# A change to a kernel

A Trainium2 kernel in Tile. Each change is traced through the code before it is run; then its result is given, and at the end why.

## The inputs

From the reference program:

~~~python
D_MODEL = 2048
BATCH = 1
SEQ = 256
DEPTH = 2
GRID_W = 64
N_MEM = 256
EPS = 1e-6
SSM_GROUP = 16
SSM_STATE = 64
SSM_GROUPS = 48
SSM_WIDTH = SSM_GROUPS * SSM_GROUP
DN_HEADS = 6
DN_HEAD_DIM = 128
DN_WIDTH = DN_HEADS * DN_HEAD_DIM
DN_CONV = 5
DN_CHUNK = 64
ATT_HEADS = 8
ATT_KV_HEADS = 2
ATT_HEAD_DIM = 128
ATT_WIDTH = ATT_HEADS * ATT_HEAD_DIM
ATT_KV_WIDTH = ATT_KV_HEADS * ATT_HEAD_DIM
ATT_BLOCK = 128
ROPE_THETA = 10000.0
MEM_HEADS = 4
MEM_HEAD_DIM = 128
MEM_WIDTH = MEM_HEADS * MEM_HEAD_DIM
N_BRANCH = 4
BRANCH_WIDTHS = (SSM_WIDTH, DN_WIDTH, ATT_WIDTH, MEM_WIDTH)
BRANCH_OFFSETS = (0, SSM_WIDTH, SSM_WIDTH + DN_WIDTH, SSM_WIDTH + DN_WIDTH + ATT_WIDTH)
BRANCH_TOTAL = SSM_WIDTH + DN_WIDTH + ATT_WIDTH + MEM_WIDTH
IN_SPLITS = (
    SSM_WIDTH, SSM_WIDTH,
    DN_WIDTH, DN_WIDTH, DN_WIDTH, 2 * DN_HEADS, 2 * DN_HEADS, DN_WIDTH,
    ATT_WIDTH, ATT_KV_WIDTH, ATT_KV_WIDTH, ATT_WIDTH,
    MEM_WIDTH, MEM_WIDTH,
    N_BRANCH * D_MODEL,
)
~~~

The reference program's inputs, by name, type and shape:

~~~text
x: float32 [1, 256, 2048]
mem: float32 [1, 256, 2048]
norm_g: float32 [2, 2048]
w_in: float32 [2, 2048, 16408]
ssm_a_re: float32 [2, 2, 48, 64]
ssm_a_im: float32 [2, 2, 48, 64]
ssm_log_step: float32 [2, 2, 48]
ssm_b_re: float32 [2, 2, 48, 64, 16]
ssm_b_im: float32 [2, 2, 48, 64, 16]
ssm_c_re: float32 [2, 2, 48, 16, 64]
ssm_c_im: float32 [2, 2, 48, 16, 64]
ssm_d: float32 [2, 768]
ssm_w_glu: float32 [2, 768, 768]
ssm_b_glu: float32 [2, 768]
dn_conv: float32 [2, 2304, 5]
dn_a_log: float32 [2, 2, 6]
dn_dt_bias: float32 [2, 2, 6]
dn_norm_g: float32 [2, 128]
attn_q_norm: float32 [2, 128]
attn_k_norm: float32 [2, 128]
mem_norm_g: float32 [2, 2048]
w_mem_kv: float32 [2, 2048, 1024]
w_branch: float32 [2, 3072, 2048]
w_out: float32 [2, 2048, 2048]
final_norm_g: float32 [2048]
~~~

## The kernel

This version passes the check below. Parts that the changes do not touch are left out, as marked.

~~~python
import math
from contextlib import ExitStack
import numpy as np
import concourse.bass as bass
import concourse.tile as tile
from concourse import mybir
F32 = mybir.dt.float32
F32R = mybir.dt.float32r
AF = mybir.ActivationFunctionType
ALU = mybir.AluOpType
AX = mybir.AxisListType
AP = bass.AP
PSUM = bass.MemoryType.PSUM
DRAM = bass.MemoryType.DRAM
D_MODEL = 2048
# ... lines 16 to 19 left out
G_SSM, N_SSM, P_SSM = 48, 64, 16
SSM_W = 768
DN_H = 6
# ... lines 23 to 25 left out
HD = 128
KT = D_MODEL // 128
NT = SEQ // 128
CW = 1024
# ... lines 30 to 51 left out
BR_W = {"A": 768, "B": 768, "C": 1024, "M": 512}
BR_IX = {"A": 0, "B": 1, "C": 2, "M": 3}
class Unit:
    def __init__(self, kind, name, src, nk, layer, idx=0, br=None):
        self.kind, self.name, self.src, self.nk = kind, name, src, nk
        self.layer, self.idx, self.br = layer, idx, br
# ... lines 58 to 64 stand in the diff
    def add(kind, name, src, n=1, **kw):
        w = {"T": 256, "N": 512, "D": 128}[kind]
        for i in range(n // w):
            U.append(Unit(kind, name, (src[0], src[1] + i * w), KT, layer, i, **kw))
# ... lines 69 to 79 left out
        elif w in ("d0", "d1", "d2"):
# ... lines 81 to 90 left out
        elif w in ("zm", "zc", "zb", "za"):
# ... lines 92 to 110 left out
    for layer in range(DEPTH):
# ... lines 112 to 133 left out
        def put(name, v, p0=0):
            o, n = SMALL[name]
            out[l, p0:p0 + v.shape[0], o:o + n] = v
# ... lines 137 to 141 left out
        cw = inp["dn_conv"][l].reshape(3, DN_H, HD, 5)
# ... lines 143 to 152 left out
        st = np.broadcast_to(inp["ssm_log_step"][l][:, None, :], (2, N_SSM, G_SSM)).reshape(128, G_SSM)
# ... lines 154 to 162 left out
    def put(name, v):
        o, n = CONSTS[name]
        out[:, o:o + n] = v
# ... lines 166 to 181 left out
    def put(self, *tiles):
        self.free += tiles
class Meter:
    def __init__(self, eng, load, name, per, fixed):
        self._e, self._load, self._name, self._per, self._fixed = eng, load, name, per, fixed
    def __getattr__(self, name):
# ... lines 188 to 192 left out
            return f(*args, **kw)
# ... lines 194 to 199 stand in the diff
        self.ready, self.count, self.acts = set(), {}, {}
        self.fibers, self.deferred, self.tick_no, self.rank = [], [], 0, 0
        self.load = {"V": 0.0, "S": 0.0}
        self.V = Meter(tc.nc.vector, self.load, "V", 1.04e-3, 0.06)
        self.S = Meter(tc.nc.scalar, self.load, "S", 0.84e-3, 0.19)
        self.G, self.PE = tc.nc.gpsimd, tc.nc.tensor
# ... lines 206 to 214 left out
        self.banks = Bank([self.psb.tile([128, 512], F32, name=f"bank{i}") for i in range(4)])
        self.scr = Bank([t(f"scr{i}", [128, 512]) for i in range(NSCR)])
        st = t("stat", [128, 4, 8])
        self.stat = Bank([st[:, i] for i in range(4)])
        self.xm = t("xm", [128, NT * D_MODEL])
        self.gt = t("gt", [128, 2, 512])
# ... lines 221 to 223 left out
        self.nss, self.mss = (k[:, i, 0:4, :].rearrange("p i t -> p t i") for i in range(2))
        (self.ns, self.nr), (self.ms, self.mr) = ((k[:, i, 4, :], k[:, i, 5, :]) for i in range(2))
        self.x1 = [self.dram.tile([SEQ, D_MODEL], F32, name=f"x{i}") for i in range(1, DEPTH)]
        self.oTd = {br: self.dram.tile([BR_W[br], SEQ], F32, name=f"oT{br}") for br in "ABCM"}
        self.gd = {br: self.dram.tile([4, 128, NT, 512], F32, name=f"gates{br}") for br in "AB"}
    def slot(self, tag, name, shape, dt=F32):
        return self.const.tile(shape, dt, tag=tag, name=name)
    def act_tiles(self, i, name):
        a = self.slot(f"act{i}0", name + "0", [128, 8, 2, 256], F32R)
        return [a[:, 0:4], a[:, 4:8]] + [self.slot(f"act{i}{j}", f"{name}{j}", [128, 4, 2, 256], F32R) for j in (2, 3)]
    def spawn(self, gen, rank=None):
        self.fibers.append([self.tick_no, gen, self.rank if rank is None else rank])
        self.fibers.sort(key=lambda f: f[2])
    def wait(self, key):
        while key not in self.ready:
            yield 1
    def take(self, bank, n):
        while len(bank.free) < n:
            yield 1
        out, bank.free = bank.free[:n], bank.free[n:]
        return out
    def get(self, bank):
        return (yield from self.take(bank, 1))[0]
# ... lines 247 to 249 left out
        out, bank.free = bank.free[:n], bank.free[n:]
        return out
    def tick(self):
        self.tick_no += 1
        for e in self.load:
# ... lines 255 to 261 stand in the diff
                break
# ... lines 263 to 268 left out
    def need(self, key):
        guard = 0
        while key not in self.ready:
            self.tick()
            guard += 1
            assert guard < 100000, f"never ready: {key}"
    def stream_setup(self):
        self.queue, self.units = [], []
        for layer in range(DEPTH):
# ... lines 278 to 297 left out
            lo = self.lop.tile([128, CW], F32R, tag="lo", name="lo")
# ... lines 299 to 302 left out
    def run_unit(self, u, act, nt=NT):
        nc = self.nc
        acc = self.psa.tile([128, 2, 512], F32, tag="acc", name="acc")
        k = 0
        for j in range(u.nch):
            n = u.ch0 + j
            self.pump_split(n + self.AHEAD)
            self.pump_raw(n + self.AHEAD + 2)
            hi, lo = self.split.pop(n)
# ... lines 312 to 319 stand in the diff
                    wh, wl = hi[:, c:c + 512], lo[:, c:c + 512]
                    for t in range(2):
                        xh, xl = act[k // 4][:, k % 4, 0, t * 128:(t + 1) * 128], act[k // 4][:, k % 4, 1, t * 128:(t + 1) * 128]
                        o = acc[:, t, :]
                        nc.tensor.matmul(o, xh, wh, start=fl["start"], stop=False)
                        nc.tensor.matmul(o, xh, wl, start=False, stop=False)
                        nc.tensor.matmul(o, xl, wh, start=False, stop=fl["stop"])
                else:
                    xh, xl = act[k // 4][:, k % 4, 0, :], act[k // 4][:, k % 4, 1, :]
                    for t in range(u.cols // 128):
                        wh, wl = hi[:, c + t * 128:c + (t + 1) * 128], lo[:, c + t * 128:c + (t + 1) * 128]
                        o = acc[:, t, 0:256]
                        nc.tensor.matmul(o, wh, xh, start=fl["start"], stop=False)
# ... lines 333 to 338 stand in the diff
        if scale is None:
            self.S.activation(out=hi, in_=src, func=AF.Copy)
            self.V.tensor_tensor(out=lo, in0=src, in1=hi.bitcast(F32), op=ALU.subtract)
# ... lines 342 to 345 left out
    def T(self, out, in_):
        p = in_.shape[0]
        self.nc.tensor.transpose(out=out, in_=in_, identity=self.ident[0:p, 0:p])
# ... lines 349 to 361 left out
    def sm(self, l, name):
        o, n = SMALL[name]
        return self.small_t[:, o:o + n]
# ... lines 365 to 370 left out
    def sum_squares(self, ss, tok, t, i):
        s = yield from self.get(self.scr)
        self.S.activation(out=s, in_=tok[:, t, i * 512:(i + 1) * 512], func=AF.Square, accum_out=ss[:, t, i:i + 1])
        self.scr.put(s)
    def norm_scale(self, tok, stats):
# ... lines 376 to 387 stand in the diff
                for t in range(NT):
                    self.T(bank[:, i * 256 + t * 128:i * 256 + (t + 1) * 128], tok[:, t, (k + i) * 128:(k + i + 1) * 128])
            for i in range(2):
                s = g if isinstance(g, float) else g[:, k + i:k + i + 1]
# ... lines 392 to 411 stand in the diff
        sc = yield from self.get(self.banks)
# ... lines 413 to 419 left out
        st = yield from self.get(self.stat)
        self.V.tensor_reduce(out=st[:, 0:2], in_=sc.rearrange("p (t k) -> p t k", t=2), axis=AX.X, op=ALU.max, negate=True)
# ... lines 422 to 431 left out
        self.V.reciprocal(out=st[:, 6:8], in_=st[:, 4:6])
# ... lines 433 to 457 left out
        self.S.activation(out=o[:, 0:256], in_=ob[:, 0:256], func=AF.Copy, scale=0.5)
# ... lines 459 to 462 left out
    def done(self, key):
        self.count[key] = self.count.get(key, 0) - 1
        if self.count[key] <= 0:
            self.ready.add(key)
    def expect(self, key, n):
        self.count[key] = n
    def mem_fiber(self, l):
        yield from self.wait(("mq", l))
# ... lines 471 to 479 left out
    def att_fiber(self, l):
        nc = self.nc
        V = self.V
        yield from self.wait(("akv", l))
# ... lines 484 to 500 left out
        for t in range(NT):
            for i, (c, w) in enumerate(((0, 512), (512, 512), (1024, 256))):
# ... lines 503 to 506 left out
                self.scr.put(s)
# ... lines 508 to 515 stand in the diff
        V.tensor_scalar(out=self.att_s, in0=self.att_r[:, :, 0:ATT_H], scalar1=HD ** -0.5, scalar2=None, op0=ALU.mult)
        for t in range(NT):
            for i, (c, w, g) in enumerate(((0, 512, 0), (512, 512, 0), (1024, 256, 1))):
# ... lines 519 to 557 left out
    def dn_setup(self):
# ... lines 559 to 561 left out
        self.UA = [t(f"UA{i}", [128, 2, 2, 384]) for i in range(2)]
        self.gcol = t("gcol", [128, NT, 128])
        self.dnst = [t(f"dnst{i}", [128, 16]) for i in range(2)]
        self.dng = t("dng", [128, 4])
        self.Rd = self.dram.tile([2, DN_H, 4, SEQ], F32, name="Rd")
# ... lines 567 to 578 stand in the diff
        S.activation(out=e[0:64, 0:256], in_=e[0:64, 0:256], func=AF.Exp, scale=-1.0)
        S.activation(out=e[0:64, 0:256], in_=e[0:64, 0:256], func=AF.Ln, bias=self.onec[0:64])
        S.activation(out=self.dng[0:64, 0:1], in_=self.sm(l, "a_log")[0:64], func=AF.Exp)
        V.tensor_scalar(out=gb[64:128, 0:256], in0=gb[64:128, 0:256], scalar1=1.0, scalar2=-0.5, op0=ALU.add, op1=ALU.mult)
        V.scalar_tensor_tensor(out=z[0:64, 0:256], in0=z[0:64, 0:256], scalar=0.0, in1=e[0:64, 0:256], op0=ALU.max, op1=ALU.add)
        V.tensor_scalar(out=z[0:64, 0:256], in0=z[0:64, 0:256], scalar1=self.dng[0:64, 0:1], scalar2=-1.0, op0=ALU.mult, op1=ALU.mult)
        yield 0
        one = e[:, 256:512]
        V.memset(one, 1.0)
        R = self.Rb.rearrange("p a b c -> p (a b) c")
        V.memset(R[0:64], 0.0)
        for a in range(4):
            w = 256 - 64 * a
            V.tensor_tensor_scan(out=R[0:6, a, 64 * a:256], data0=one[0:6, 0:w], data1=z[0:6, 64 * a:256],
                                 initial=0.0, op0=ALU.mult, op1=ALU.add)
            w = 64 * a + 64
            V.tensor_tensor_scan(out=R[32:38, a, 0:w][:, ::-1], data0=one[32:38, 0:w], data1=z[32:38, 0:w][:, ::-1],
                                 initial=0.0, op0=ALU.mult, op1=ALU.add)
        yield 0
        for a in range(4):
            V.tensor_copy(out=gb[0:64, 64 * a:64 * a + 64], in_=R[0:64, a, 64 * a:64 * a + 64])
        for d in range(2):
            nc.gpsimd.dma_start(out=self.Rd[d], in_=R[32 * d:32 * d + DN_H])
        V.tensor_scalar(out=self.dng[:, 1:2], in0=self.sm(l, "dn_g"), scalar1=-0.5, scalar2=None, op0=ALU.mult)
        self.scr.put(z)
        self.scr.put(e)
        yield 1
        bank = yield from self.get(self.banks)
        for t in range(NT):
            self.T(bank[:, t * 128:(t + 1) * 128], gb[:, t * 128:(t + 1) * 128])
        self.scr.put(gb)
        yield 1
        S.activation(out=self.gcol, in_=bank[:, 0:256].rearrange("p (t r) -> p t r", t=2), func=AF.Copy)
        self.banks.put(bank)
        self.ready.add(("dab", l))
# ... lines 614 to 626 stand in the diff
                d = q - 2
                a, b = max(0, -d), 256 - max(0, d)
                V.scalar_tensor_tensor(out=c[:, a:b], in0=x[:, a + d:b + d], scalar=w[:, q:q + 1], in1=c[:, a:b],
                                       op0=ALU.mult, op1=ALU.add)
# ... lines 631 to 652 stand in the diff
                vts = [k1[:, 1280 + 256 * i:1536 + 256 * i].rearrange("p (t d) -> p t d", t=2) for i in range(2)]
            for i in range(2):
                h = 2 * g + i
                st, vt, UA = self.dnst[i], vts[i], self.UA[i]
# ... lines 657 to 731 left out
            for i in range(2):
                for q in range(4):
                    nc.sync.dma_start(out=T1[i][32 * q:32 * q + 32, :, 32 * q:32 * q + 32],
# ... lines 735 to 798 stand in the diff
        yield 1
        bank = yield from self.get(self.banks)
# ... lines 801 to 816 stand in the diff
        bank = yield from self.get(self.banks)
        for t, terms in enumerate((((0, 0, 0), (1, 0, 2), (1, 1, 3)), ((0, 1, 0), (0, 2, 1), (1, 2, 3)))):
            for n, (d, b, x) in enumerate(terms):
# ... lines 820 to 823 left out
        V.tensor_scalar(out=st[:, 0:2], in0=st[:, 0:2], scalar1=4.0 * EPS * HD, scalar2=None, op0=ALU.mult)
        V.scalar_tensor_tensor(out=st[:, 12:14], in0=st[:, 12:14], scalar=1.0 / HD, in1=st[:, 0:2], op0=ALU.mult, op1=ALU.add)
        G.tensor_tensor(out=st[:, 12:14], in0=st[:, 12:14], in1=self.mhalf.to_broadcast([128, 2]), op=ALU.pow)
        yield 1
        on = w_
        for t in range(NT):
            S.activation(out=on[:, t * 128:(t + 1) * 128], in_=bank[:, t * 128:(t + 1) * 128], func=AF.Copy,
                         scale=st[:, 12 + t:13 + t])
        self.banks.put(bank)
        yield 1
        bank = yield from self.get(self.banks)
        for t in range(NT):
            self.T(bank[:, t * 128:(t + 1) * 128], on[:, t * 128:(t + 1) * 128])
        yield 1
        S.activation(out=on[:, 256:512], in_=bank[:, 0:256], func=AF.Copy, scale=self.dng[:, 1:2])
# ... lines 839 to 844 stand in the diff
        self.Ud = self.dram.tile([SSM_W, 8, 32], F32, name="Ud")
        self.Kd = self.dram.tile([12, 128, 352], F32, name="Kd")
        self.Wd = self.dram.tile([128, 2, G_SSM, 128], F32, name="Wd")
        self.Cd = self.dram.tile([12, 128, 2, 512], F32, name="Cd")
        self.Bd = self.dram.tile([12, 128, 2, 512], F32, name="Bd")
# ... lines 850 to 855 left out
    def evac_u(self, u, acc, l):
        for i in range(2):
            self.S.activation(out=self.gt[:, i, 0:256].rearrange("p (j c) -> p j c", j=8),
                              in_=acc[:, i, 0:256].rearrange("p (c j) -> p j c", j=8), func=AF.Copy)
        self.nc.scalar.dma_start(out=self.Ud[u.idx * 256:(u.idx + 1) * 256].rearrange("(m p) j c -> p m (j c)", p=128),
# ... lines 861 to 871 stand in the diff
        lam8 = self.lam8
        P, T1, T2, *PW = yield from self.take(self.scr, 5)
        E = lambda i: P[:, 48 * i:48 * i + 48]
# ... lines 875 to 877 left out
        tt = lambda o, a, b, op: V.tensor_tensor(out=o, in0=a, in1=b, op=op)
        S.activation(out=lst, in_=lst, func=AF.Exp)
# ... lines 880 to 882 left out
        S.activation(out=mag, in_=mag, func=AF.Exp)
        V.tensor_scalar(out=k, in0=th, scalar1=1.0 / (2.0 * math.pi), scalar2=12582912.0, op0=ALU.mult, op1=ALU.add)
        V.tensor_scalar(out=k, in0=k, scalar1=12582912.0, scalar2=None, op0=ALU.subtract)
# ... lines 886 to 888 left out
        for n, cc in enumerate((c1, c2, c3)):
            V.scalar_tensor_tensor(out=r, in0=k, scalar=-cc, in1=th if n == 0 else r, op0=ALU.mult, op1=ALU.add)
        V.tensor_scalar(out=r, in0=r, scalar1=-3.1415925, scalar2=3.1415925, op0=ALU.max, op1=ALU.min)
        S.activation(out=sh, in_=r, func=AF.Sin, scale=0.5)
        S.activation(out=r, in_=r, func=AF.Sin)
# ... lines 894 to 897 left out
        V.tensor_scalar(out=sh, in0=sh, scalar1=-2.0, scalar2=1.0, op0=ALU.mult, op1=ALU.add)
# ... lines 899 to 919 left out
        S.activation(out=lam8[:, 1, :], in_=pw[1][:, 8, :], func=AF.Copy, scale=-1.0)
        nr, den, x1, x2, cr, ci = E(3), E(4), E(5), E(6), E(7), E(8)
        V.tensor_scalar(out=nr, in0=pw[0][:, 1, :], scalar1=-1.0, scalar2=None, op0=ALU.add)
# ... lines 923 to 926 left out
        V.reciprocal(out=den, in_=den)
# ... lines 928 to 936 left out
        for hf in range(2):
# ... lines 938 to 953 left out
        dd = P[:, 0:192].rearrange("p (b o) -> p b o", o=16)
        nc.scalar.dma_start(out=P[:, 0:192], in_=par[:, 144:336])
# ... lines 956 to 1045 stand in the diff
        ut = self.slot(f"act{aux}2", "s5u", [128, G_SSM, 32])
        for j in range(8):
            nc.sync.dma_start(out=ut[16 * j:16 * j + 16], in_=self.Ud[:, j, :].rearrange("(g i) c -> i g c", i=16))
        V.memset(Sx[:, :, :, 0:1], 0.0)
        def chunk_sums(blocks):
            for b in blocks:
                gs = slice(4 * b, 4 * b + 4)
# ... lines 1053 to 1078 left out
        yield from self.wait(("sums", l))
        t = yield from self.get(self.scr)
        v = [t[:, 96 * i:96 * i + 96].rearrange("p (r g) -> p r g", r=2) for i in range(2)]
        tt = lambda o, a, b, op: V.tensor_tensor(out=o, in0=a, in1=b, op=op)
# ... lines 1083 to 1130 left out
        yield from self.wait(("yo", l))
# ... lines 1132 to 1136 left out
        sy = self.slot(f"act{aux}0", "sy", [128, 6, 2, 256], F32R)
        nc.sync.dma_start(out=Y, in_=self.Yd.rearrange("(m p) j c -> p m (j c)", p=128))
        V.tensor_scalar(out=self.hbg, in0=self.sm(l, "b_glu"), scalar1=0.5, scalar2=None, op0=ALU.mult)
        yield 2
        for m in range(0, 6, 2):
# ... lines 1142 to 1149 left out
            self.hi_lo(sy[:, m:m + 2, 0, :], sy[:, m:m + 2, 1, :], Y[:, m:m + 2, :], 0.5)
            yield 0
# ... lines 1152 to 1161 stand in the diff
        for i in range(2):
            m = 2 * u.idx + i
            S.activation(out=s[:, i * 256:(i + 1) * 256], in_=acc[:, i, 0:256], func=AF.Tanh, scale=0.5, bias=self.hbg[:, m:m + 1])
        y = self.sY[:, 2 * u.idx:2 * u.idx + 2, :].rearrange("p m c -> p (m c)")
        V.scalar_tensor_tensor(out=s, in0=s, scalar=1.0, in1=y, op0=ALU.add, op1=ALU.mult)
# ... lines 1167 to 1175 left out
        self.S.activation(out=s, in_=z, func=AF.Tanh, scale=0.5)
        self.V.scalar_tensor_tensor(out=s, in0=s, scalar=1.0, in1=z, op0=ALU.add, op1=ALU.mult)
        self.V.tensor_tensor(out=s, in0=s, in1=o, op=ALU.mult)
        self.hi_lo(self.y[:, 2 * u.idx:2 * u.idx + 2, 0, :], self.y[:, 2 * u.idx:2 * u.idx + 2, 1, :], s)
    def tok_tile(self, ap):
        return ap.rearrange("p (t d) -> p t d", t=NT)
    def load_mem(self, l, tok, queue):
# ... lines 1183 to 1196 stand in the diff
            if u.name in ("km", "vm"):
                key = ("memT", l)
            elif u.name == "prod":
                key = ("y" + u.br, l)
# ... lines 1201 to 1216 stand in the diff
            if u.name == "prod" and u.br in self.gd:
# ... lines 1218 to 1225 stand in the diff
        if u.idx == 0:
            self.kmT = self.slot("kv0", "kmT", [128, MEM_H, 2, 256], F32R)
# ... lines 1228 to 1246 left out
        self.S.activation(out=self.cq[:, :, u.idx * 512:(u.idx + 1) * 512], in_=acc, func=AF.Copy)
    def evac_akv(self, u, acc, l):
        self.S.activation(out=self.cq[:, :, 1024:1536], in_=acc, func=AF.Copy)
# ... lines 1250 to 1261 stand in the diff
        if u.br in self.gd:
            self.nc.scalar.dma_start(out=self.gd[u.br][u.idx], in_=self.gt)
    def evac_prod(self, u, acc, l):
        V = self.V
        m = self.merged[:, :, u.idx * 512:(u.idx + 1) * 512]
        stored = u.br in self.gd
        for t in range(NT) if stored else (slice(0, NT),):
            g = u.gate[t] if stored else self.gt
            o = m if u.br == "M" else g
            V.scalar_tensor_tensor(out=o, in0=g, scalar=1.0, in1=acc[:, t], op0=ALU.add, op1=ALU.mult)
            if u.br != "M":
# ... lines 1273 to 1284 stand in the diff
                    if l + 1 < DEPTH:
# ... lines 1286 to 1288 left out
                    if l + 1 < DEPTH:
                        tok = self.slot("y", "memtok", [128, NT * D_MODEL])
# ... lines 1291 to 1295 left out
    def evac_out(self, u, acc, l):
        x = self.x_new[:, :, u.idx * 512:(u.idx + 1) * 512]
        self.V.tensor_tensor(out=x, in0=x, in1=acc, op=ALU.add)
        if l + 1 < DEPTH:
            self.nc.gpsimd.dma_start(out=self.x1[l].rearrange("(t p) d -> p t d", p=128)[:, :, u.idx * 512:(u.idx + 1) * 512], in_=x)
        def fiber():
            for t in range(NT):
                yield from self.sum_squares(self.nss, self.x_new, t, u.idx)
# ... lines 1304 to 1310 stand in the diff
        self.spawn(fiber())
    def finish(self):
        V = self.V
        V.tensor_reduce(out=self.ns, in_=self.nss, axis=AX.X, op=ALU.add)
# ... lines 1315 to 1358 left out
~~~

## The check

Each version is built for the chip and then run in the instruction-level simulator with its race detector on. The run must end, and the outputs must be finite and agree with the reference within bounds. A version can fail by a data race, a semaphore race, a deadlock, NaN or inf, wrong values, a read of memory that it has not written, or a refusal by the build. The simulator fills memory that was never written with NaN and refuses most reads of bytes that still belong to an earlier tile. Tile gives a tile its slot at its first write; tiles of one tag take their slots in the order in which the code first writes them, while other ready work may be reordered; a deadlock over slots is found when the kernel is built.

## Change 1, to the kernel above

~~~diff
--- before.py
+++ after.py
@@ -58,7 +58,7 @@
         self.kpc = {"T": 4, "N": 2, "D": 8}[kind]
         self.cols = {"T": 256, "N": 512, "D": 128}[kind]
         self.nch = -(-nk // self.kpc)
-ORDER = ("dab d0 u mem mq aq akv gB0123 d1 gA01 zm gpM0123 d2 gA23 zc gpC0123 zb pB0123 glu za pA0123 out",
+ORDER = ("dab d0 u mem mq aq akv gB0123 gA0 d1 zm gpM0123 zc gpC0123 d2 gA123 zb pB0123 glu za pA0123 out",
          "mem dab d0 u mq aq akv gB01 d1 gB23 zm gpM0123 d2 zc gpC0123 gA0123 zb pB0123 glu za pA0123 out")
 def layer_units(layer):
     U = []
@@ -194,6 +194,7 @@
         return call
 class Builder:
     SPARE = {"V": 1.45, "S": 1.6}
+    EVAC = {"dqkv": 3.4, "zm": 1.8, "zc": 1.8, "zb": 1.8, "za": 1.8, "prod": 2.2, "out": 1.1, "mq": 0.7, "km": 0.7, "vm": 1.2}
     AHEAD = 2
     def __init__(self, ctx, tc, a, out):
         self.tc, self.nc, self.a, self.out = tc, tc.nc, a, out
@@ -255,7 +256,9 @@
             self.load[e] = max(0.0, self.load[e] - self.SPARE[e])
         todo, self.deferred = self.deferred, []
         for f in todo:
+            v = self.load["V"]
             f()
+            self.load["V"] = v
         while max(self.load.values()) < 1.2:
             f = next((f for f in self.fibers if f[0] <= self.tick_no), None)
             if f is None:
@@ -312,8 +315,8 @@
             for kk in range(u.kpc):
                 if k >= u.nk:
                     break
-                if u.name == "out" and u.idx == 0 and k % 4 == 0:
-                    self.need(("mT", u.layer, k // 4))
+                if k % 4 == 0:
+                    self.need(u.key + (k // 4,))
                 fl = dict(start=k == 0, stop=k == u.nk - 1)
                 c = kk * u.cols
                 if u.kind == "N":
@@ -333,6 +336,7 @@
                         nc.tensor.matmul(o, wh, xl, start=False, stop=False)
                         nc.tensor.matmul(o, wl, xh, start=False, stop=fl["stop"])
                 k += 1
+            self.load["V"] += self.EVAC.get(u.name, 0.0) / u.nch
             self.tick()
         return acc
     def hi_lo(self, hi, lo, src, scale=None):
@@ -376,12 +380,15 @@
         ss, s, r = stats
         self.V.tensor_reduce(out=s, in_=ss, axis=AX.X, op=ALU.add)
         self.rsqrt(r, s, 1.0 / D_MODEL)
-        for t in range(NT):
-            for q in range(2):
-                x = tok[:, t, q * 1024:(q + 1) * 1024]
-                self.V.tensor_scalar(out=x, in0=x, scalar1=r[:, t:t + 1], scalar2=None, op0=ALU.mult)
-                yield 0
-    def to_act(self, act, tok, g, ks, wait=1):
+        for q in range(4):
+            for t in range(NT):
+                x = tok[:, t, q * 512:(q + 1) * 512]
+                if t:
+                    self.V.tensor_scalar(out=x, in0=x, scalar1=r[:, t:t + 1], scalar2=None, op0=ALU.mult)
+                else:
+                    self.S.activation(out=x, in_=x, func=AF.Copy, scale=r[:, t:t + 1])
+            yield 0
+    def to_act(self, act, tok, g, ks, key, wait=1):
         for k in ks:
             bank = yield from self.get(self.banks)
             for i in range(2):
@@ -392,20 +399,24 @@
                 a = act[(k + i) // 4][:, (k + i) % 4]
                 self.hi_lo(a[:, 0, :], a[:, 1, :], bank[:, i * 256:(i + 1) * 256], s)
             self.banks.put(bank)
-            if wait and k % 4 == 2:
-                yield wait
-    def load_norm(self, src, tok, g, act, stats, key, queue):
+            if k % 4 == 2:
+                self.ready.add(key + (k // 4,))
+                if wait:
+                    yield wait
+    def load_norm(self, src, tok, g, act, stats, key, queues):
         v = src.rearrange("(t p) d -> p t d", p=128)
-        for i in range(4):
-            queue.dma_start(out=tok[:, :, i * 512:(i + 1) * 512], in_=v[:, :, i * 512:(i + 1) * 512])
+        for t in range(NT):
+            for i, q in enumerate(queues):
+                w = D_MODEL // len(queues)
+                q.dma_start(out=tok[:, t, i * w:(i + 1) * w], in_=v[:, t, i * w:(i + 1) * w])
         yield 0
-        for i in range(4):
-            for t in range(NT):
+        for t in range(NT):
+            for i in range(4):
                 yield from self.sum_squares(stats[0], tok, t, i)
-            yield 0
+                yield 0
         yield from self.norm_scale(tok, stats)
         self.acts[key] = act = self.act_tiles(act, key[0])
-        yield from self.to_act(act, tok, g, range(0, KT, 2))
+        yield from self.to_act(act, tok, g, range(0, KT, 2), key)
         self.ready.add(key)
     def attend(self, qT, kT, v, oT, scale, key):
         nc = self.nc
@@ -508,8 +519,7 @@
                 yield 0
         self.rsqrt(self.att_r, ss, 1.0 / HD)
         yield 0
-        for key in ("kvm", "prep"):
-            yield from self.wait((key, l))
+        yield from self.wait(("kvm", l))
         kv = self.slot(f"act{aux}0", "ckv", [128, 4, 2, 256], F32R)
         ckT, avs = kv[:, 0:2], kv[:, 2:4]
         cqT = self.slot("y", "cqT", [128, 8, 2, 256], F32R)
@@ -567,12 +577,13 @@
         self.Sd = [self.dram.tile([4, 2, 4, 32, 32], F32, name=f"Sd{i}") for i in range(2)]
         self.Xd = [self.dram.tile([4, 2, 4, 32, 32], F32, name=f"Xd{i}") for i in range(2)]
     def evac_dab(self, u, acc, l):
-        self.spawn(self.dab_fiber(acc, l))
-    def dab_fiber(self, acc, l):
+        self.S.activation(out=self.gcol, in_=acc[:, 0, 0:256].rearrange("p (t r) -> p t r", t=2), func=AF.Copy)
+        self.spawn(self.dab_fiber(l))
+    def dab_fiber(self, l):
         nc = self.nc
         V, S = self.V, self.S
         z, e, gb = yield from self.take(self.scr, 3)
-        src = acc[:, 0, 0:256]
+        src = self.gcol.rearrange("p t r -> p (t r)")
         S.activation(out=gb[64:128, 0:256], in_=src[64:128], func=AF.Tanh, scale=0.5)
         S.activation(out=z[0:64, 0:256], in_=src[0:64], func=AF.Identity, bias=self.sm(l, "dt")[0:64])
         S.activation(out=e[0:64, 0:256], in_=z[0:64, 0:256], func=AF.Abs)
@@ -614,13 +625,13 @@
         self.expect(("B", l), DN_H)
     def evac_dqkv(self, u, acc, l):
         V = self.V
-        for i in range(2):
+        def tile(i):
             j = 2 * u.idx + i
             h, t = divmod(j, 3)
             o = 5 * j
             w = self.sm(l, "conv")[:, o:o + 5]
             x = acc[:, i, 0:256]
-            s = self.gt[:, i, :]
+            s = self.gt[:, 0, :]
             c = s[:, 0:256]
             self.S.activation(out=c, in_=x, func=AF.Copy, scale=w[:, 2:3])
             for q in (0, 1, 3, 4):
@@ -631,22 +642,23 @@
             self.S.activation(out=s[:, 256:512], in_=c, func=AF.Tanh, scale=0.5)
             V.scalar_tensor_tensor(out=self.hT[:, (h % 2) * 3 + t, :], in0=s[:, 256:512], scalar=1.0, in1=c,
                                    op0=ALU.add, op1=ALU.mult)
-        if u.idx % 3 == 2:
-            self.ready.add(("h", l, u.idx // 3))
+            if i == 0:
+                self.deferred.append(lambda: tile(1))
+            elif u.idx % 3 == 2:
+                self.ready.add(("h", l, u.idx // 3))
+        tile(0)
     def dn_fiber(self, l):
         nc = self.nc
         V, S, G, PE = self.V, self.S, self.G, self.PE
         yield from self.wait(("dab", l))
-        if l:
-            yield from self.wait(("prep", l))
+        yield from self.wait(("prep", l))
         for g in range(DN_H // 2):
             yield from self.wait(("h", l, g))
             hT = self.hT
             if g == 0:
                 yield from self.wait(("M", l))
-                k0 = self.slot("kv0", "dnz", [128, 4, 512])
+                k0 = self.slot("kv0", "dnz", [128, 2, 512])
                 T1 = [k0[:, i].rearrange("p (m c) -> p m c", m=4) for i in range(2)]
-                V1, V2 = (k0[:, 2 + i].rearrange("p (m c) -> p m c", m=4) for i in range(2))
                 G.memset(k0, 0.0)
                 k1 = self.slot("kv1", "dnx", [128, 2048])
                 X, tmp = k1[0:32, 0:1024], k1[0:32, 1024:1024 + 256]
@@ -735,64 +747,54 @@
                                 in_=self.Xd[g % 2][q, i].rearrange("m i j -> i m j"))
             yield 2
             for i in range(2):
-                h = 2 * g + i
-                yield from self.dn_head(l, h, self.UA[i], T1[i], V1, V2, vts[i], self.dnst[i])
-    def dn_head(self, l, h, UA, T1, V1, V2, vt, st):
+                self.spawn(self.dn_head(l, 2 * g + i, self.UA[i], T1[i], vts[i], self.dnst[i]))
+            yield from self.wait(("dnh", l, 2 * g))
+            yield from self.wait(("dnh", l, 2 * g + 1))
+    def dn_head(self, l, h, UA, T1, vt, st):
         nc = self.nc
         V, S, G, PE = self.V, self.S, self.G, self.PE
         N = UA[:, 1]
         m4 = lambda x: x.rearrange("p (m c) -> p m c", m=4)
-        blk = lambda d, r, n, c, w: N[r:r + n, d, :].rearrange("p (b c) -> p b c", b=3)[:, 0:3:2, c:c + w]
-        for r in (0, 64):
-            G.tensor_copy(out=V1[r:r + 32, 0:2, r + 32:r + 64], in_=blk(0, r, 32, r + 32, 32))
-            G.tensor_copy(out=V1[r + 32:r + 64, 2:4, r:r + 32], in_=blk(1, r + 32, 32, r, 32))
-        G.tensor_copy(out=V2[0:64, 0:2, 64:128], in_=blk(0, 0, 64, 64, 64))
-        G.tensor_copy(out=V2[64:128, 2:4, 0:64], in_=blk(1, 64, 64, 0, 64))
-        lo = T1
-        up_, zt_, u2_, l2_ = yield from self.take(self.scr, 4)
-        up, zt = m4(up_), m4(zt_)
-        V.transpose(out=up_, in_=lo.rearrange("p m c -> p (m c)"))
-        yield 1
-        for lev in range(2):
-            P = [(up if m < 2 else lo)[:, m, :] for m in range(4)]
-            T = [(lo if m < 2 else up)[:, m, :] for m in range(4)]
-            Vm = (V1, V2)[lev]
+        up_, lo_, w_ = yield from self.take(self.scr, 3)
+        up, lo, w = m4(up_), m4(lo_), m4(w_)
+        V.transpose(out=up_, in_=T1.rearrange("p m c -> p (m c)"))
+        S.activation(out=lo, in_=T1, func=AF.Copy)
+        yield 1
+        for n in (32, 64):
+            blocks = [(m, r, r + n) if m < 2 else (m, r + n, r) for m in range(4) for r in range(0, 128, 2 * n)]
             bank = yield from self.get(self.banks)
-            for m in range(4):
-                PE.matmul(bank[:, m * 128:(m + 1) * 128], Vm[:, m, :], T[m], start=True, stop=True)
+            for m, s, t in blocks:
+                c = 256 * (m % 2) + t
+                PE.matmul(bank[t:t + n, (m % 2) * n:(m % 2 + 1) * n], N[s:s + n, m // 2, c:c + n],
+                          (lo if m < 2 else up)[s:s + n, m, s:s + n], start=True, stop=True, tile_position=(s, t))
             yield 1
-            S.activation(out=zt_, in_=bank, func=AF.Copy)
+            z = w_[:, 0:2 * n]
+            S.activation(out=z, in_=bank[:, 0:2 * n], func=AF.Copy)
             self.banks.put(bank)
             yield 1
-            if lev == 0:
-                for w in range(2):
-                    bank = yield from self.get(self.banks)
-                    for m in range(4):
-                        a, b = (zt[:, m, :], P[m]) if (m < 2) == (w == 0) else (P[m], zt[:, m, :])
-                        PE.matmul(bank[:, m * 128:(m + 1) * 128], a, b, start=True, stop=True)
-                    yield 1
-                    src = (up, lo)[w].rearrange("p m c -> p (m c)")
-                    V.tensor_tensor(out=(u2_, l2_)[w], in0=src, in1=bank, op=ALU.add)
-                    self.banks.put(bank)
-                up, lo = m4(u2_), m4(l2_)
-                yield 1
-            else:
-                bank = yield from self.get(self.banks)
-                for m in range(4):
-                    PE.matmul(bank[:, m * 128:(m + 1) * 128], zt[:, m, :], P[m], start=True, stop=True)
-                yield 1
-                pf_ = up_
-                V.tensor_tensor(out=pf_[:, 0:256], in0=u2_[:, 0:256], in1=bank[:, 0:256], op=ALU.add)
-                V.tensor_tensor(out=pf_[:, 256:512], in0=l2_[:, 256:512], in1=bank[:, 256:512], op=ALU.add)
-                self.banks.put(bank)
-                self.scr.put(zt_)
-        pf = m4(pf_)
-        yield 1
-        w_, r_ = u2_, l2_
-        w = m4(w_)
+            bs, bt = yield from self.take(self.banks, 2)
+            for m, s, t in blocks:
+                zb = z[t:t + n, (m % 2) * n:(m % 2 + 1) * n]
+                p = (up if m < 2 else lo)[t:t + n, m, t:t + n]
+                PE.matmul(bs[s:s + n, (m % 2) * n:(m % 2 + 1) * n], zb, p, start=True, stop=True, tile_position=(t, s))
+                if n == 32:
+                    PE.matmul(bt[t:t + n, (m % 2) * n:(m % 2 + 1) * n], p, zb, start=True, stop=True, tile_position=(t, t))
+            yield 1
+            bs2, bt2 = (b[:, 0:2 * n].rearrange("p (m c) -> p m c", m=2) for b in (bs, bt))
+            for r in range(0, 128, 2 * n):
+                i, j = slice(r, r + n), slice(r + n, r + 2 * n)
+                S.activation(out=up[i, 0:2, j], in_=bs2[i], func=AF.Copy)
+                V.tensor_copy(out=lo[j, 2:4, i], in_=bs2[j])
+                if n == 32:
+                    S.activation(out=lo[j, 0:2, i], in_=bt2[j], func=AF.Copy)
+                    V.tensor_copy(out=up[i, 2:4, j], in_=bt2[i])
+            self.banks.put(bs, bt)
+            yield 1
+        pf = [(up if m < 2 else lo)[:, m, :] for m in range(4)]
+        r_ = up_[:, 256:512]
         bank = yield from self.get(self.banks)
-        PE.matmul(bank[:, 0:128], pf[:, 0, :], vt[:, 0, :], start=True, stop=True)
-        PE.matmul(bank[:, 128:256], pf[:, 3, :], vt[:, 1, :], start=True, stop=True)
+        PE.matmul(bank[:, 0:128], pf[0], vt[:, 0, :], start=True, stop=True)
+        PE.matmul(bank[:, 128:256], pf[3], vt[:, 1, :], start=True, stop=True)
         yield 1
         S.activation(out=w[:, 0:4:3, :], in_=bank[:, 0:256].rearrange("p (m c) -> p m c", m=2), func=AF.Copy)
         self.banks.put(bank)
@@ -801,16 +803,15 @@
         PE.matmul(bank[:, 0:128], N[:, 1, 128:256], w[:, 3, :], start=True, stop=True)
         PE.matmul(bank[:, 128:256], N[:, 0, 128:256], w[:, 0, :], start=True, stop=True)
         yield 1
-        V.tensor_tensor(out=r_[:, 0:256], in0=vt.rearrange("p t d -> p (t d)"), in1=bank[:, 0:256], op=ALU.add)
+        V.tensor_tensor(out=r_, in0=vt.rearrange("p t d -> p (t d)"), in1=bank[:, 0:256], op=ALU.add)
         self.banks.put(bank)
         yield 1
         bank = yield from self.get(self.banks)
-        PE.matmul(bank[:, 0:128], pf[:, 1, :], r_[:, 128:256], start=True, stop=True)
-        PE.matmul(bank[:, 128:256], pf[:, 2, :], r_[:, 0:128], start=True, stop=True)
-        self.scr.put(pf_)
+        PE.matmul(bank[:, 0:128], pf[1], r_[:, 128:256], start=True, stop=True)
+        PE.matmul(bank[:, 128:256], pf[2], r_[:, 0:128], start=True, stop=True)
         yield 1
         S.activation(out=w[:, 1:3, :], in_=bank[:, 0:256].rearrange("p (m c) -> p m c", m=2), func=AF.Copy)
-        self.scr.put(r_)
+        self.scr.put(up_, lo_)
         self.banks.put(bank)
         yield 1
         A = UA[:, 0]
@@ -839,6 +840,7 @@
         self.banks.put(bank)
         nc.scalar.dma_start(out=self.oTd["B"][h * HD:(h + 1) * HD, :], in_=on[:, 256:512])
         self.scr.put(w_)
+        self.ready.add(("dnh", l, h))
         self.done(("B", l))
     def s5_setup(self):
         self.hbg = self.t("hbg", [128, 6])
@@ -861,11 +863,11 @@
                                  in_=self.gt[:, :, 0:256])
         if u.idx == 2:
             self.ready.add(("u", l))
-    def s5_prep(self, l, room):
+    def s5_prep(self, l):
         nc = self.nc
         V, S, G, PE = self.V, self.S, self.G, self.PE
         par = self.a["s5"][l]
-        u0, u1 = room
+        u0, u1 = (x.rearrange("p a b c -> p (a b c)") for x in self.UA)
         Bb = [u0[:, 768 * i:768 * (i + 1)].rearrange("p (g i) -> p g i", i=16) for i in range(2)]
         LB, LC = ([u1[:, 768 * j + 384 * i:768 * j + 384 * (i + 1)] for i in range(2)] for j in range(2))
         q8 = lambda x: x.rearrange("p (q g) -> p q g", q=8)
@@ -956,90 +958,92 @@
         four = lambda x: x.rearrange("p (g q i) -> p g q i", g=4, q=8)
         row = lambda x, gs: x[:, gs].rearrange("p g (q i) -> p g q i", q=1).to_broadcast([128, 4, 8, 16])
         tab = lambda x, gs: q8(x)[:, :, gs].rearrange("p q (g i) -> p g q i", i=1).to_broadcast([128, 4, 8, 16])
-        def sums():
-            for b in range(12):
-                gs = slice(4 * b, 4 * b + 4)
-                bb, lb = [row(x, gs) for x in Bb], [tab(x, gs) for x in LB]
-                *o, t, w = yield from self.take(self.scr, 4)
+        def sums(o, b):
+            for hf in range(2):
+                bank = yield from self.get(self.banks)
+                for q in range(4):
+                    g = 2 * hf + q // 2
+                    self.T(bank[:, q * 128:(q + 1) * 128], o[q % 2][:, g * 128:(g + 1) * 128])
+                yield 1
+                w = yield from self.get(self.scr)
+                S.activation(out=w, in_=bank, func=AF.Copy)
+                nc.scalar.dma_start(out=self.Bd[b][:, hf], in_=w)
+                self.banks.put(bank)
+                self.scr.put(w)
+            self.scr.put(*o)
+            self.done(("prep", l))
+        def kernels(ct, cw, bm, b):
+            for i in range(2):
+                nc.sync.dma_start(out=self.Cd[b][:, i], in_=ct[i])
+            bank = yield from self.get(self.banks)
+            for i in range(2):
+                for g in range(4):
+                    PE.matmul(bank[32 * g:32 * g + 32, 0:128], bm[:, i, g].rearrange("p d i -> p (d i)"),
+                              ct[i][:, g * 128:(g + 1) * 128], start=i == 0, stop=i == 1, tile_position=(0, 32 * g))
+            yield 1
+            S.activation(out=cw[:, 400:512], in_=bank[:, 16:128], func=AF.Copy)
+            tt(cw[:, 384:400], bank[:, 0:16], dd[:, b], ALU.add)
+            self.banks.put(bank)
+            self.scr.put(*ct)
+            yield 1
+            nc.sync.dma_start(out=self.Kd[b][:, 112:240], in_=cw[:, 384:512])
+            self.scr.put(cw)
+            self.done(("kernels", l))
+            self.done(("prep", l))
+        self.expect(("prep", l), 24)
+        self.expect(("kernels", l), 12)
+        for b in range(12):
+            gs = slice(4 * b, 4 * b + 4)
+            *o, t, cw = yield from self.take(self.scr, 4)
+            nc.sync.dma_start(out=cw[:, 0:128].rearrange("p (r c) -> p r c", r=2),
+                              in_=par[:, 1872:3408].rearrange("p (r c) -> p r c", r=2)[:, :, 64 * b:64 * b + 64])
+            bm = cw[:, 128:384].rearrange("p (r g d i) -> p r g d i", r=2, g=4, d=2)
+            G.memset(cw[:, 128:384], 0.0)
+            bb, lb = [row(x, gs) for x in Bb], [tab(x, gs) for x in LB]
+            for i in range(2):
+                tt(four(o[i]), bb[0], lb[i], ALU.mult)
+                yield 0
+                tt(four(t), bb[1], lb[1 - i], ALU.mult)
+                yield 0
+                tt(o[i], o[i], t, ALU.add if i else ALU.subtract)
+                yield 0
+            for d in range(2):
                 for i in range(2):
-                    tt(four(o[i]), bb[0], lb[i], ALU.mult)
-                    yield 0
-                    tt(four(t), bb[1], lb[1 - i], ALU.mult)
-                    yield 0
-                    tt(o[i], o[i], t, ALU.add if i else ALU.subtract)
-                    yield 0
+                    S.activation(out=bm[64 * d:64 * d + 64, i, :, d, :], in_=Bb[i][64 * d:64 * d + 64, gs], func=AF.Copy)
+            yield 1
+            self.spawn(sums(o, b))
+            ct = yield from self.take(self.scr, 2)
+            cc = [cw[:, 64 * i:64 * i + 64].rearrange("p (g q i) -> p g q i", g=4, q=1).to_broadcast([128, 4, 8, 16])
+                  for i in range(2)]
+            lc = [tab(x, gs) for x in LC]
+            for i in range(2):
+                tt(four(ct[i]), cc[0], lc[i], ALU.mult)
+                yield 0
+                tt(four(t), cc[1], lc[1 - i], ALU.mult)
+                yield 0
+                if i == 0:
+                    tt(ct[0], ct[0], t, ALU.subtract)
+                else:
+                    V.scalar_tensor_tensor(out=ct[1], in0=ct[1], scalar=-1.0, in1=t, op0=ALU.mult, op1=ALU.subtract)
+                yield 0
+            self.scr.put(t)
+            yield 1
+            self.spawn(kernels(ct, cw, bm, b))
+        yield from self.wait(("kernels", l))
+        self.scr.put(P)
+        yield 1
+        for d in range(2):
+            off = self.Kd.offset + d * 16 * 352 + (7 + 7 * d) * 16
+            for j in range(8):
+                nc.sync.dma_start(out=self.Wd[16 * j:16 * j + 16, d],
+                                  in_=AP(self.Kd.tensor, off - 16 * j, [[352, 16], [32 * 352, G_SSM], [1, 128]]))
                 yield 1
-                W = (t, w)
-                for hf in range(2):
-                    bank = yield from self.get(self.banks)
-                    for q in range(4):
-                        g = 2 * hf + q // 2
-                        self.T(bank[:, q * 128:(q + 1) * 128], o[q % 2][:, g * 128:(g + 1) * 128])
-                    yield 1
-                    S.activation(out=W[hf], in_=bank, func=AF.Copy)
-                    nc.scalar.dma_start(out=self.Bd[b][:, hf], in_=W[hf])
-                    self.banks.put(bank)
-                self.scr.put(*o, t, w)
-            self.done(("prep", l))
-        def kernels():
-            for b in range(12):
-                gs = slice(4 * b, 4 * b + 4)
-                *ct, t, cw = yield from self.take(self.scr, 4)
-                nc.sync.dma_start(out=cw[:, 0:128].rearrange("p (r c) -> p r c", r=2),
-                                  in_=par[:, 1872:3408].rearrange("p (r c) -> p r c", r=2)[:, :, 64 * b:64 * b + 64])
-                bm = cw[:, 128:384].rearrange("p (r g d i) -> p r g d i", r=2, g=4, d=2)
-                G.memset(cw[:, 128:384], 0.0)
-                for d in range(2):
-                    for i in range(2):
-                        S.activation(out=bm[64 * d:64 * d + 64, i, :, d, :], in_=Bb[i][64 * d:64 * d + 64, gs], func=AF.Copy)
-                yield 2
-                cc = [cw[:, 64 * i:64 * i + 64].rearrange("p (g q i) -> p g q i", g=4, q=1).to_broadcast([128, 4, 8, 16])
-                      for i in range(2)]
-                lc = [tab(x, gs) for x in LC]
-                for i in range(2):
-                    tt(four(ct[i]), cc[0], lc[i], ALU.mult)
-                    yield 0
-                    tt(four(t), cc[1], lc[1 - i], ALU.mult)
-                    yield 0
-                    if i == 0:
-                        tt(ct[0], ct[0], t, ALU.subtract)
-                    else:
-                        V.scalar_tensor_tensor(out=ct[1], in0=ct[1], scalar=-1.0, in1=t, op0=ALU.mult, op1=ALU.subtract)
-                    yield 0
-                yield 1
-                for i in range(2):
-                    nc.sync.dma_start(out=self.Cd[b][:, i], in_=ct[i])
-                bank = yield from self.get(self.banks)
-                for i in range(2):
-                    for g in range(4):
-                        PE.matmul(bank[32 * g:32 * g + 32, 0:128], bm[:, i, g].rearrange("p d i -> p (d i)"),
-                                  ct[i][:, g * 128:(g + 1) * 128], start=i == 0, stop=i == 1, tile_position=(0, 32 * g))
-                yield 1
-                S.activation(out=cw[:, 400:512], in_=bank[:, 16:128], func=AF.Copy)
-                tt(cw[:, 384:400], bank[:, 0:16], dd[:, b], ALU.add)
-                self.banks.put(bank)
-                yield 1
-                nc.sync.dma_start(out=self.Kd[b][:, 112:240], in_=cw[:, 384:512])
-                self.scr.put(*ct, t, cw)
-                yield 1
-            self.scr.put(P)
-            self.done(("prep", l))
-            yield 1
-            for d in range(2):
-                off = self.Kd.offset + d * 16 * 352 + (7 + 7 * d) * 16
-                for j in range(8):
-                    nc.sync.dma_start(out=self.Wd[16 * j:16 * j + 16, d],
-                                      in_=AP(self.Kd.tensor, off - 16 * j, [[352, 16], [32 * 352, G_SSM], [1, 128]]))
-                    yield 1
-        self.expect(("prep", l), 2)
-        self.spawn(sums())
-        self.spawn(kernels())
     def s5_fiber(self, l):
         nc = self.nc
         V, S, PE = self.V, self.S, self.PE
         aux = 1 - l % 2
         yield from self.wait(("u", l))
-        yield from self.wait(("M", l))
+        yield from self.wait(("pM", l))
         yield from self.wait(("C", l))
         yield from self.wait(("prep", l))
         Sx = self.slot(f"act{aux}0", "s5s", [128, 2, G_SSM, 33])
@@ -1152,10 +1156,10 @@
         self.sY = Y
         self.acts[("sy", l)] = [sy[:, 0:4], sy[:, 4:6]]
         self.expect(("A", l), 3)
-        self.ready.add(("sy", l))
+        self.ready |= {("sy", l, 0), ("sy", l, 1)}
         if l + 1 < DEPTH:
             yield from self.wait(("B", l))
-            self.spawn(self.s5_prep(l + 1, [x.rearrange("p a b c -> p (a b c)") for x in self.UA]), 6)
+            self.spawn(self.s5_prep(l + 1), 6)
     def evac_glu(self, u, acc, l):
         S, V = self.S, self.V
         s, o = self.gt[:, 0, :], self.gt[:, 1, :]
@@ -1183,14 +1187,14 @@
         if l == 0:
             yield from self.wait(("xT", 0))
         yield from self.load_norm(self.a["mem"], self.tok_tile(tok), self.sm(l, "mem_g"), 1 - l % 2,
-                                  (self.mss, self.ms, self.mr), ("memT", l), queue)
+                                  (self.mss, self.ms, self.mr), ("memT", l), (queue,))
     def layer(self, l):
         self.merged = self.x_new = self.tok_tile(self.xm)
         if l == 0:
-            self.spawn(self.load_norm(self.a["x"], self.merged, self.sm(0, "norm_g"), 0, (self.nss, self.ns, self.nr), ("xT", 0), self.nc.sync))
+            self.spawn(self.load_norm(self.a["x"], self.merged, self.sm(0, "norm_g"), 0, (self.nss, self.ns, self.nr), ("xT", 0),
+                                      (self.nc.sync, self.nc.scalar)))
             self.spawn(self.load_mem(0, self.xm, self.nc.scalar))
-            room = self.slot("y", "prep", [128, 2, 1536])
-            self.spawn(self.s5_prep(0, [room[:, i] for i in range(2)]), 1)
+            self.spawn(self.s5_prep(0), 1)
         for f, rank in ((self.mem_fiber, 2), (self.dn_fiber, 3), (self.att_fiber, 4), (self.s5_fiber, 5)):
             self.spawn(f(l), rank)
         for u in self.units[l]:
@@ -1201,16 +1205,17 @@
             elif u.name == "glu":
                 key = ("sy", l)
             elif u.name == "out":
-                key = ("mT", l, 0)
+                key = ("mT", l)
             else:
                 key = ("xT", l)
-            self.need(key)
-            if u.name == "zm":
-                self.need(("C", l))
+            u.key = key
+            if u.name == "prod" and u.br == "M":
+                self.need(("cqT", l))
             if u.name == "dqkv" and u.idx % 3 == 0 and u.idx:
                 self.need(("hfree", l, u.idx // 3 - 1))
+            if u.name[0] == "z" and u.idx == 0:
+                self.need((u.br, l))
             if u.name[0] == "z":
-                self.need((u.br, l))
                 self.deferred.append(lambda u=u: self.nc.sync.dma_start(
                     out=self.gt[:, 1, :].rearrange("p (t q) -> p t q", t=2),
                     in_=self.oTd[u.br][u.idx * 256:(u.idx + 1) * 256, :].rearrange("(t p) q -> p t q", p=128)))
@@ -1218,8 +1223,8 @@
                 u.gate = self.take_now(self.scr, 2)
                 for t in range(NT):
                     self.nc.sync.dma_start(out=u.gate[t], in_=self.gd[u.br][u.idx][:, t, :])
-            act = self.acts[key]
-            acc = self.run_unit(u, act)
+            self.need(key + (0,))
+            acc = self.run_unit(u, self.acts[key])
             f = getattr(self, "evac_" + u.name)
             self.deferred.append(lambda f=f, u=u, acc=acc: f(u, acc, l))
     def evac_km(self, u, acc, l):
@@ -1250,12 +1255,15 @@
         self.ready.add(("akv", l))
     def evac_zm(self, u, acc, l):
         if u.name == "zm" and u.idx == 0:
+            self.y = self.slot(f"act{1 - l % 2}2", "ym", [128, 4, 2, 256], F32R)
+            self.acts[("yM", l)] = [self.y]
+        elif u.name == "zc" and u.idx == 0:
             self.y = self.slot("y", "y", [128, 8, 2, 256], F32R)
-            for br in "ABCM":
+            for br in "ABC":
                 self.acts[("y" + br, l)] = [self.y[:, 0:4], self.y[:, 4:8]]
         self.zgate(u, acc, u.br)
-        if (u.idx + 1) * 256 == BR_W[u.br]:
-            self.ready.add(("y" + u.br, l))
+        if u.idx % 2 or (u.idx + 1) * 256 == BR_W[u.br]:
+            self.ready.add(("y" + u.br, l, u.idx // 2))
     evac_zc = evac_za = evac_zb = evac_zm
     def evac_gate(self, u, acc, l):
         self.S.activation(out=self.gt, in_=acc, func=AF.Tanh, scale=0.5)
@@ -1273,12 +1281,13 @@
                 V.tensor_tensor(out=m[:, t], in0=m[:, t], in1=g, op=ALU.add)
         if stored:
             self.scr.put(*u.gate)
+        if u.br == "M" and u.idx == 3:
+            self.ready.add(("pM", l))
         if u.br == "A":
             if u.idx == 0:
-                self.acts[("mT", l, 0)] = self.act_tiles(1 - l % 2, "mT")
+                self.acts[("mT", l)] = self.act_tiles(1 - l % 2, "mT")
             def fiber():
-                yield from self.to_act(self.acts[("mT", l, 0)], self.merged, 0.5, range(4 * u.idx, 4 * u.idx + 4, 2))
-                self.ready.add(("mT", l, u.idx))
+                yield from self.to_act(self.acts[("mT", l)], self.merged, 0.5, range(4 * u.idx, 4 * u.idx + 4, 2), ("mT", l))
                 if u.idx == 3:
                     xo = self.a["x"] if l == 0 else self.x1[l - 1]
                     v = xo.rearrange("(t p) d -> p t d", p=128)
@@ -1304,7 +1313,7 @@
             if u.idx == 3 and l + 1 < DEPTH:
                 yield from self.norm_scale(self.x_new, (self.nss, self.ns, self.nr))
                 self.acts[("xT", l + 1)] = act = self.act_tiles(1 - l % 2, "xT")
-                yield from self.to_act(act, self.x_new, self.sm(l + 1, "norm_g"), range(0, KT, 2))
+                yield from self.to_act(act, self.x_new, self.sm(l + 1, "norm_g"), range(0, KT, 2), ("xT", l + 1))
                 self.ready.add(("xT", l + 1))
             elif u.idx == 3:
                 yield from self.finish()
~~~

### Trace

1. Hunks in order.
- `ORDER`: layer 0 unit order changes.
- `EVAC`, `tick`, `run_unit`: pacing, and a `need(u.key + (k // 4,))` per act tile.
- `norm_scale`: 512-wide pieces, t=0 on ScalarE.
- `to_act`, `load_norm`: keys per act tile, loads over a tuple of queues.
- `att_fiber`: the `prep` wait goes.
- `evac_dab`: `acc` is copied into `gcol`, and the fiber reads `gcol`.
- `evac_dqkv`: both halves use `gt[:, 0, :]`, the second one deferred.
- `dn_fiber`: `k0` shrinks to [128,2,512], `V1`/`V2` go, two `dn_head` fibers run together, key `dnh`.
- `dn_head`: tiled matmuls into `bank`, `bs`, `bt`; 3 scratch tiles.
- `s5_prep`: uses `UA`; `sums` and `kernels` are spawned per block.
- `s5_fiber`: waits for `pM`; `sy` keys per tile.
- `layer`: `u.key`, `need(("cqT", l))`, branch need only at idx 0.
- `evac_zm`: new slot `act{aux}2` "ym"; tag "y" allocated at zc.
- `evac_prod`, `evac_out`: `pM`, `mT`, `xT` keys.

2. Are the per-tile keys all set? `to_act` with `range(0, KT, 2)` adds `k // 4` at k = 2, 6, 10, 14, giving 0 to 3. For `mT`, `range(4*idx, 4*idx+4, 2)` adds idx at k = 4·idx+2. For y: M has width 512, so idx 1 adds 0. C adds 0 and 1 at idx 1 and 3. A and B (768) add 0 at idx 1 and 1 at idx 2, and six k-tiles need exactly 0 and 1. `sy` sets 0 and 1. `acts[key]` is assigned before `key + (0,)` is set in each case. The line that would set `("cqT", l)` lies in the left-out lines 519 to 557, and no printed line adds it.

3. Is `gcol` read before it is overwritten? `evac_dab` writes all of `gcol` on ScalarE. The fiber reads `src[64:128]` and `src[0:64]`, and its last copy rewrites `gcol` later. All are accesses to one tile, ordered by tile dependencies. `load_norm` writes `tok[:, t, i*w:(i+1)*w]` with w = 1024 or 2048, covering all 2048 columns per t before `sum_squares` reads them.

4. Does `tile(1)` lose `acc` or `gt`? `tick` swaps `deferred` for an empty list before running it, so `tile(1)` runs one tick after `tile(0)`. A T unit has nch = 16/4 = 4 ticks, so `tile(1)` is emitted during the next unit's second tick. That is ahead of the next evacuation, which is the next writer of `gt[:, 0]`. A following z unit loads only `gt[:, 1, :]`, which dqkv no longer touches. `acc` is a tile handle, and its slot is released only after its last reader.

5. First matmul group of `dn_head`, n = 32. `blocks` holds (m, s, t):
- m = 0, 1: (0,32) and (64,96).
- m = 2, 3: (32,0) and (96,64).
Outputs are `bank[t:t+32, (m%2)*32:...]`. The operands `N[s:s+32]` and `lo`/`up[s:s+32]` start at s, and the output starts at t, matching `tile_position=(s, t)`. Quadrant 1 is written only from row tile 0, quadrant 3 from 64, quadrant 0 from 32, quadrant 2 from 96. All 128 partitions of columns 0:64 are written, so the copy into `z` reads written bytes. Each matmul has `start=True, stop=True`, so cleared bits cost nothing.

6. Four row tiles write this one bank, in distinct quadrants. The Trainium skill, "PSUM — Partial Sum Buffer", quotes the vendor: different row tiles cannot access the same PSUM bank at the same time, and software must synchronise them. Its measured collision is for one bank and quadrant. The unit of the quoted rule is the bank. The same page also reports clean runs for different quadrants, but those are for pairs of different engines, not for two TensorE writes.

7. What separates the writes? The issue sequence is (0,32), (64,96), (0,32), (64,96), (32,0), (96,64), (32,0), (96,64), back to back on TensorE, with the `yield 1` only after the loop. Tile gives two TensorE instructions queue order only, which by the vendor's rule does not suffice across row tiles writing one bank. The Trainium skill, "TensorE: Matmul & The Clock Gate", states that matmuls on distinct row groups run concurrently, about 4 ns apart. The first two matmuls, from rows 0 and 64, therefore overlap in one 2 KiB bank. `self.banks` holds [128,512] fp32 tiles, one bank each. No printed line inserts a wait. This is a PSUM bank conflict, at l = 0, g = 0, head 0, n = 32.

8. The same pattern repeats. `bs` is written with `tile_position=(t, s)` from rows 32, 96, 0, 64, and `bt` with (t, t) from the same four rows. At n = 64 the blocks are (0,64) for m < 2 and (64,0) for m ≥ 2, so two row tiles share `bank` and two share `bs`. The removed code used full 128-row matmuls only. The tiled matmuls in `kernels` use `tile_position=(0, 32 * g)`, one row tile with several column tiles, which the vendor's rule allows.

9. The evacuation of `bs` and `bt`. At n = 32, ScalarE reads `bs2[i]` (quadrants 0, 2) and VectorE reads `bs2[j]` (1, 3), with the reverse for `bt2`. The quadrants differ, and Tile serialises two engines on one bank anyway. `bt` is not read at n = 64, where it is not written.

10. Values. `up` and `lo` are fully written, by the 32×32 transpose and by the copy of `T1`, whose off-diagonal blocks hold the zeros from `G.memset(k0, 0.0)`. The old add placed products onto zero blocks, so a plain copy is equal. `up[i, 0:2, j]` takes `bs2[i]`, the m < 2 results with s = r, and `lo[j, 2:4, i]` takes the m ≥ 2 results with s = r+n. `r_ = up_[:, 256:512]` overlays `up` for m = 2, 3, while `pf[2]` and `pf[3]` come from `lo` and `pf[1]` from `up[:, 1]`. No live operand is overwritten.

11. Pools. Each head holds 3 scratch tiles and takes at most 2 of 4 banks at once, having put its earlier bank back, so two heads fit. In `s5_prep`, a block takes 4, then 2. `sums` needs one more while holding `o`, and `kernels` needs none. NSCR is not printed, so the total cannot be formed. `prep` counts 12 + 12 = 24 and matches `expect`. `dn_fiber` now waits for `prep` before writing `UA`. Both heads finish (`dnh`) before the next g rewrites `T1` and `UA`.

12. Tags. "cqT" precedes "y" because zc needs `("C", l)` at idx 0. "ym" in `act{aux}2` precedes `s5u`, which waits for `pM`. The `need(("C", l))` before zm is gone, and zm no longer takes tag "y".

13. Weighing. The row-tile writes of steps 7 and 8 stand in printed lines and occur on every schedule. A missing `cqT` key or scratch starvation would stop the build earlier, but both rest on unseen lines. The conflict could go unreported if it is judged per quadrant rather than per bank, and the remaining code traces as correct, so a pass is the main alternative. The forecast is a PSUM bank conflict at the first tiled matmuls of `dn_head`.

Verdict before the run: it fails with a data race (chance of passing: 36 in 100).

### Result

The version passed the check.

## Why change 1 passed

A near version failed with a data race:

~~~text
PsumBankConflict: PSUM bank conflict (core 0): PE WRITE(bank1_76) and the earlier PE WRITE(bank1_76) both use PSUM bank 5, partitions 32-63, and nothing orders them: the earlier instruction is PE instruction #2872 and engine PE is only synchronized with PE instructions through #2824. PSUM collision: two Tensor Engine matmuls from different row tiles (stationary operands at SBUF partitions 32 and 0, tiling mode 32x32) write the same PSUM bank quadrant (partitions 32-63 and 32-63) without ordering. The PE array runs different row tiles of one tiling mode concurrently; on trn2 this is NRT error 1004 (PSUM_COLLISION) at 4 or more fp32 columns per matmul and silently wrong sums at 1-2 columns.
[cut]
~~~

From that version to this one:

~~~diff
--- before.py
+++ after.py
@@ -773,18 +773,21 @@
             self.banks.put(bank)
             yield 1
-            bank = yield from self.get(self.banks)
+            bs, bt = yield from self.take(self.banks, 2)
             for m, s, t in blocks:
                 zb = z[t:t + n, (m % 2) * n:(m % 2 + 1) * n]
                 p = (up if m < 2 else lo)[t:t + n, m, t:t + n]
-                PE.matmul(bank[s:s + n, m * n:(m + 1) * n], zb, p, start=True, stop=True, tile_position=(t, s))
+                PE.matmul(bs[s:s + n, (m % 2) * n:(m % 2 + 1) * n], zb, p, start=True, stop=True, tile_position=(t, s))
                 if n == 32:
-                    PE.matmul(bank[t:t + n, m * n:(m + 1) * n], p, zb, start=True, stop=True, tile_position=(t, t))
+                    PE.matmul(bt[t:t + n, (m % 2) * n:(m % 2 + 1) * n], p, zb, start=True, stop=True, tile_position=(t, t))
             yield 1
-            bm = bank[:, 0:4 * n].rearrange("p (m c) -> p m c", m=4)
+            bs2, bt2 = (b[:, 0:2 * n].rearrange("p (m c) -> p m c", m=2) for b in (bs, bt))
             for r in range(0, 128, 2 * n):
-                ms = (slice(0, 4), slice(0, 4)) if n == 32 else (slice(0, 2), slice(2, 4))
-                S.activation(out=up[r:r + n, ms[0], r + n:r + 2 * n], in_=bm[r:r + n, ms[0]], func=AF.Copy)
-                V.tensor_copy(out=lo[r + n:r + 2 * n, ms[1], r:r + n], in_=bm[r + n:r + 2 * n, ms[1]])
-            self.banks.put(bank)
+                i, j = slice(r, r + n), slice(r + n, r + 2 * n)
+                S.activation(out=up[i, 0:2, j], in_=bs2[i], func=AF.Copy)
+                V.tensor_copy(out=lo[j, 2:4, i], in_=bs2[j])
+                if n == 32:
+                    S.activation(out=lo[j, 0:2, i], in_=bt2[j], func=AF.Copy)
+                    V.tensor_copy(out=up[i, 2:4, j], in_=bt2[i])
+            self.banks.put(bs, bt)
             yield 1
         pf = [(up if m < 2 else lo)[:, m, :] for m in range(4)]
~~~

The riskiest place is the tiled matmuls of `dn_head`. At n = 32, `blocks` gives (s, t) = (0,32), (64,96) for m < 2 and (32,0), (96,64) for m ≥ 2.

The message states the deciding rule: two matmuls from different row tiles of one tiling mode must not write the same bank quadrant unordered. `bs, bt = yield from self.take(self.banks, 2)` keeps it. In `bs`, partitions 0, 64, 32, 96 are written only from rows 32, 96, 0, 64. In `bt`, partitions t are written only from row t.

The near version put both products in one `bank`. `tile_position=(t, t)` with t = 32 wrote partitions 32-63 from row 32. Then `tile_position=(t, s)` with (s, t) = (32, 0) wrote them from row 0. That is likely the reported pair: stationary operands at 32 and 0, partitions 32-63. The first group, `bank[t:t + n, ...]` at `(s, t)`, stands in both versions and feeds each quadrant from one row tile.

The Trainium skill, "PSUM — Partial Sum Buffer", measures this collision per bank × quadrant, as the message has it, but its vendor quote forbids the whole bank to different row tiles. The measurement does not cover two TensorE writes to distinct quadrants of one bank, and the passing layout sits in that gap. On a chip it is not run.

The trace in hindsight. Step 6 is true: "The unit of the quoted rule is the bank", and the measured collision is per bank and quadrant. Step 7 went wrong: it took the wider vendor wording as the check's rule and concluded "This is a PSUM bank conflict", which the check did not report. Step 5 already held the closing fact, one row tile per quadrant.

Step 8 listed the row tiles of `bs` and `bt` without pairing them with output quadrants. The pairing shows one row tile per quadrant, and at n = 64 one per half. It also explains the split: `bs[s:s + n]` and `bt[t:t + n]` would collide in a single bank.

Step 13, "occur on every schedule", is true of the writes but not of a fault, and its forecast of a conflict at the first tiled matmuls fell with step 7. The sequences and counts of steps 5, 7, 8 and 11 recount correctly. The `cqT` key and scratch doubts did not arise in the passing version.

To carry over. Where a change adds `tile_position` matmuls back to back into a PSUM bank, tabulate output quadrant against row tile for each bank: the reported conflict is one quadrant written from two row tiles of one tiling mode. A layout with several row tiles in distinct quadrants of one bank passed the simulator and stays open for the chip.
